# A change to a kernel

A Trainium2 kernel in Tile. Each change is traced through the code before it is run; then its result is given, and at the end why.

## The inputs

From the reference program:

~~~python
D_MODEL = 1024
BATCH = 1
SEQ = 512
DEPTH = 2
CHUNK = 64
N_MIXERS = 2
N_SB_LAYERS = (DEPTH + 1) // 2
N_TM_LAYERS = DEPTH // 2
SB_HEADS = 16
SB_HEAD_DIM = D_MODEL // SB_HEADS
SB_QBLOCK = 128
TM_CHUNK = 128
TM_GROUPS = 8
TM_GROUP_DIM = D_MODEL // TM_GROUPS
D_FF = -(-8 * D_MODEL // (3 * 256)) * 256
EPS = 1e-6
kernel_name = "hybrid_stickbreak_tokenmlp_swiglu"
_drawn_inputs = setup_inputs
def setup_inputs(seed: int = 0) -> dict:
    key = jax.random.key(seed)
    ks = jax.random.split(key, 24)
    D = D_MODEL
    def nrm(k, shape, s):
        return jax.random.normal(k, shape, jnp.float32) * s
    return {
        "x": nrm(ks[0], (BATCH, SEQ, D), 1.0),
        "c": nrm(ks[1], (BATCH, D), 1.0),
        "mix_ada_w": nrm(ks[2], (DEPTH, D, 3 * D), 0.5 * D ** -0.5),
        "mix_ada_b": nrm(ks[3], (DEPTH, 3 * D), 0.02),
        "mix_pre_g": 1.0 + nrm(ks[4], (DEPTH, D), 0.02),
        "mix_post_g": 1.0 + nrm(ks[5], (DEPTH, D), 0.02),
        "sb_w_qkv": nrm(ks[6], (N_SB_LAYERS, D, 3 * D), D ** -0.5),
        "sb_w_o": nrm(ks[7], (N_SB_LAYERS, D, D), D ** -0.5),
        "tm_w_in": nrm(ks[8], (N_TM_LAYERS, D, 2 * D), D ** -0.5),
        "tm_ln_g": 1.0 + nrm(ks[9], (N_TM_LAYERS, D), 0.02),
        "tm_w_s": nrm(ks[10], (N_TM_LAYERS, TM_GROUPS, TM_CHUNK, TM_CHUNK), TM_CHUNK ** -0.5),
        "tm_b_s": 1.0 + nrm(ks[11], (N_TM_LAYERS, TM_GROUPS, TM_CHUNK), 0.02),
        "tm_w_out": nrm(ks[12], (N_TM_LAYERS, D, D), D ** -0.5),
        "ffn_ada_w": nrm(ks[13], (DEPTH, D, 3 * D), 0.5 * D ** -0.5),
        "ffn_ada_b": nrm(ks[14], (DEPTH, 3 * D), 0.02),
        "ffn_pre_g": 1.0 + nrm(ks[15], (DEPTH, D), 0.02),
        "ffn_post_g": 1.0 + nrm(ks[16], (DEPTH, D), 0.02),
        "ffn_w_gate": nrm(ks[17], (DEPTH, D, D_FF), D ** -0.5),
        "ffn_w_up": nrm(ks[18], (DEPTH, D, D_FF), D ** -0.5),
        "ffn_w_down": nrm(ks[19], (DEPTH, D_FF, D), D_FF ** -0.5),
    }
def setup_inputs(seed=0):
    import zlib
    import numpy as np
    out = dict(_drawn_inputs(seed))
    spreads = {}
    factors = {'mix_pre_g': 5.84,
     'mix_post_g': 6.536,
     'tm_ln_g': 59.49,
     'tm_b_s': 52.241,
     'ffn_pre_g': 5.039,
     'ffn_post_g': 22.288}
    for name, (base, spread) in spreads.items():
        noise = np.random.default_rng([zlib.crc32(name.encode()), seed]).standard_normal(out[name].shape)
        drawn = base * np.exp(spread * noise) if base else spread * noise
        out[name] = __import__('jax').numpy.asarray(drawn.astype(out[name].dtype))
    for name, factor in factors.items():
        out[name] = (out[name] * factor).astype(out[name].dtype)
    return out
~~~

## The kernel

This version passes the check below. Parts that the changes do not touch are left out, as marked.

~~~python
from contextlib import ExitStack
import numpy as np
import concourse.bass as bass
import concourse.tile as tile
from concourse import mybir
from concourse._compat import with_exitstack
F32 = mybir.dt.float32
F32R = mybir.dt.float32r
AF = mybir.ActivationFunctionType
ALU = mybir.AluOpType
P = 128
T = 512
NT = T // P
D = 1024
KD = D // P
DFF = 2816
KF = DFF // P
# ... lines 18 to 20 left out
def trunk(ctx: ExitStack, tc: tile.TileContext, A: dict, out: bass.AP):
    nc = tc.nc
    consts = ctx.enter_context(tc.tile_pool(name="consts", bufs=1))
    wraw = ctx.enter_context(tc.tile_pool(name="wraw", bufs=2))
    wpool = ctx.enter_context(tc.tile_pool(name="wpool", bufs=5))
    adas = ctx.enter_context(tc.tile_pool(name="adas", bufs=1))
    npool = ctx.enter_context(tc.tile_pool(name="npool", bufs=2))
    small = ctx.enter_context(tc.tile_pool(name="small", bufs=4))
    s4 = ctx.enter_context(tc.tile_pool(name="s4", bufs=28))
    dram = ctx.enter_context(tc.tile_pool(name="dram", bufs=1, space=bass.MemoryType.DRAM))
    psum = ctx.enter_context(tc.tile_pool(name="psum", bufs=1, space=bass.MemoryType.PSUM))
    uid = [0]
    last_sqrt = [None]
    last_act = [None]
    def nm(s):
        uid[0] += 1
        return f"{s}_{uid[0]}"
    def slot(dt, name, a=2, b=512):
# ... lines 39 to 45 stand in the diff
            self.engine, self.prev, self.chain = engine, None, False
        def __getattr__(self, name):
            f = getattr(self.engine, name)
            def call(*a, **k):
                b = f(*a, **k)
                if self.chain and self.prev is not None:
                    order(b, self.prev)
# ... lines 53 to 59 stand in the diff
        pe["prev"] = b
    def order(b, before):
        tc.add_manual_dep(
            b.ins, before.ins.name,
# ... lines 64 to 66 left out
    def mm(o, l, r, start, stop, after=None):
        b = nc.tensor.matmul(o, l, r, start=start, stop=stop, skip_group_check=True)
        pe_op(b)
        if after is not None:
            order(b, after)
    last_tp = [None]
    def transpose(o, i):
        last_tp[0] = nc.tensor.transpose(o, i, ident)
        pe_op(last_tp[0])
    def mm3(o, lh, ll, rh, rl, start, stop):
# ... lines 77 to 84 stand in the diff
        else:
            act.activation(hi, src, AF.Copy)
        dve.tensor_tensor(lo, src, hi.bitcast(F32), ALU.subtract)
    stream = []
    got = []
# ... lines 90 to 92 left out
    raws = []
    def wload():
        src, a, b, key = stream[len(raws)]
        if src is None:
            raws.append(block_loads(key[1]))
            return
        raw = wraw.tile([P, a, b], F32, tag="raw", name=nm("raw"))
        load(raw[:], src)
        raws.append(raw)
    def wemit():
        n = len(got)
        src, a, b, key = stream[n]
# ... lines 105 to 111 left out
        raw = raws[n]
# ... lines 113 to 117 left out
    def wtile(a, b):
        turn[0] = (turn[0] + 1) % sum(c for _, c in wpools)
        pool = wpools[0][0] if turn[0] < wpools[0][1] else wpools[1][0]
        return (
            pool.tile([P, a, b], F32R, tag="wh", name=nm("wh")),
            pool.tile([P, a, b], F32R, tag="wl", name=nm("wl")),
        )
    def block_loads(idx):
        x = wraw.tile([P, KD, P], F32, tag="raw", name=nm("rawx"))
        y = fwork["raw"].tile([P, KD, P], F32, tag="raw2", name=nm("rawy"))
# ... lines 128 to 130 left out
    def blocks(xr, yr):
# ... lines 132 to 136 left out
        f13 = fp.tile([P, KD, P], F32, tag="f13", name=nm("f13"))
# ... lines 138 to 150 left out
        def half(t, i):
# ... lines 152 to 156 left out
    taken = [0]
    def wget(src, look=3):
        n = taken[0]
        taken[0] += 1
        while len(got) < min(n + 1 + look, len(stream)):
            wemit()
        assert stream[n][3] == src, (stream[n][3], src)
        return got[n]
    def wadd(key, a, b, *idx):
        ap = A[key]
# ... lines 167 to 176 stand in the diff
    for i in range(1, NPAIR):
        wadd("wqk", 8, P, i, 0)
        wadd("wqk", 8, P, i, 1)
    for k in range(KD):
        wadd("wo", 1, D, k)
    for l in range(2):
        for f in range(NH):
            wadd("wgu", 8, P, l, f, 0)
# ... lines 185 to 192 stand in the diff
            for hf in range(2):
                for j in range(4):
                    wadd("win_v", 2, 512, hf, j)
            for m in range(NU, KD):
                wadd("win_u", 8, P, m)
            for k in range(KD):
# ... lines 199 to 245 stand in the diff
            ]
            self.gen = self.run()
            self.todo = [(s, part, k) for _, _, s, part in self.parts for k in range(KD)]
            self.raws = []
# ... lines 250 to 263 stand in the diff
                        load(raw, A["ada"][s, part, k])
                        yield
                    else:
                        self.ahead(1 + (k + 1 < KD or name != self.parts[-1][0]))
                        raw = self.raws.pop(0)
                    ada_stt(acc, raw, k)
                    if not self.slots:
                        yield
            for name, at, s, part in self.parts:
                acc = ada[name, at]
# ... lines 274 to 277 left out
                for b in range(2):
                    c = slice(b * 512, (b + 1) * 512)
                    h = adas.tile([P, 512], F32R, tag="acch", name=nm("acch"))
                    l = adas.tile([P, 512], F32R, tag="accl", name=nm("accl"))
# ... lines 282 to 284 left out
                    ps = self.bank()
# ... lines 286 to 293 left out
        def step(self, n=1):
            while n and next(self.gen, self) is not self:
                n -= 1
            return n
    def rms(part, first=None):
        bias = epsb
        if first is not None:
            bias = small.tile([P, 1], F32, tag="ss", name=nm("ss"))
            dve.tensor_scalar(bias[:], first, 1.0 / D, EPS, ALU.mult, ALU.add)
        sd = small.tile([P, 1], F32, tag="sd", name=nm("sd"))
        last_sqrt[0] = act.activation(sd[:], part, AF.Sqrt, bias=bias[:], scale=1.0 / D)
        r = small.tile([P, 1], F32, tag="r", name=nm("r"))
        return sd, r
# ... lines 307 to 310 left out
    def hTk(hT, k, lo, n):
        h, l = hT[k // 2]
        return h[:, k % 2, lo : lo + n], l[:, k % 2, lo : lo + n]
# ... lines 314 to 318 left out
        halves = [slice(0, 512), slice(512, D)]
        sq = [small.tile([P, 1], F32, tag=f"sq{hf}", name=nm("sq")) for hf in range(2)]
        t = npool.tile([P, D], F32, tag="n", name=nm("t"))
        for hf, c in enumerate(halves):
# ... lines 323 to 325 left out
            dve.tensor_tensor(t[:, c], y[hf][:], ada["G", s][:, c], ALU.mult)
# ... lines 327 to 336 left out
        sx = small.tile([P, 1], F32, tag="sx", name=nm("sx"))
        act.activation(junk[:], x[:], AF.Square, accum_out=sx[:])
        sd, r1 = rms(sx[:])
        dve.tensor_tensor(t[:], x[:], ada["A", s], ALU.mult)
# ... lines 341 to 380 left out
    def x_load(tt):
        t = slot(F32, "x", 1, D)[:, 0, :]
        load(t, xd[tt][:] if tt in xd else A["x"][tt * P : (tt + 1) * P, :])
        return t
    def out_proj(s, nk, get_act, wkey, J, bg, hT, nxt=(), pre=None, S=None, steps=0, bg2=None):
        last = 0 if steps else 3
# ... lines 387 to 389 left out
        def step(k, tt, a, w, halves=(0, 1)):
            for hf in halves:
                if k == 0 or k == mid and tt == last:
                    y[tt][hf] = bank("y", "p" if tt == last else "b")
                mm3(
                    y[tt][hf][:],
                    a[0][:, tt * P : (tt + 1) * P], a[1][:, tt * P : (tt + 1) * P],
                    w[0][:, 0, hf * 512 : (hf + 1) * 512],
                    w[1][:, 0, hf * 512 : (hf + 1) * 512],
                    k == 0 or k == mid and tt == last, k == nk - 1 or k + 1 == mid and tt == last,
                )
# ... lines 401 to 420 left out
        tail = [
# ... lines 422 to 425 left out
        xs = {tt: x_load(tt) for tt in range(2)}
        xin = xs.get
        for tt in range(NT):
# ... lines 429 to 439 left out
        for n, tt in enumerate((2, 3)):
# ... lines 441 to 443 left out
        if nxt:
            evacs.append(nxt[2]())
            with tc.issue_after(last_sqrt[0].ins):
                for f in evacs:
                    f()
        if hT is not None:
            for f in late:
                f()
# ... lines 452 to 569 stand in the diff
    o8 = []
    with tc.tile_pool(name="att", bufs=1) as att, tc.tile_pool(name="att2", bufs=6) as att2:
        qk = {}
        own = [slice(0, 64), slice(64, P)]
        qlow = att.tile([P, 2, 2, T], F32R, name="qlow")
        for h in range(2):
            nc.gpsimd.memset(qlow[own[1 - h], :, h, :].bitcast(F32), 0.0)
        def evac_q(i, pq):
            q = slot(F32R, "q")
            for h in range(2):
                act.activation(q[own[h], h, :], pq[own[h], :], AF.Copy, scale=0.125)
            for h in range(2):
                dve.scalar_tensor_tensor(
                    qlow[own[h], i % 2, h, :], pq[own[h], :], 0.125,
# ... lines 584 to 590 stand in the diff
            for h in range(2):
                act.activation(kt[own[h], h, :], pk[own[h], :], AF.Copy)
            for h in range(2):
                dve.tensor_tensor(
                    kt[own[1 - h], h, :], pk[own[h], :], kt[own[h], h, :].bitcast(F32),
                    ALU.subtract,
                )
            qk[i].append(kt)
        early = {"y": {3: [None, None], 2: [None, None]}, "w": []}
        def filler():
            for i in range(1, NPAIR):
                for e, evac in enumerate((evac_q, evac_k)):
                    pb = bank("pqk", "p")
# ... lines 604 to 611 left out
            for tt, y in early["y"].items():
                tok = slice(tt * P, (tt + 1) * P)
                for k, w in enumerate(early["w"]):
                    for hf in range(2):
                        if k == 0:
                            y[hf] = bank("y", "p" if tt == 3 else "b")
                        c = slice(hf * 512, (hf + 1) * 512)
                        mm3(
                            y[hf][:], o8[k][:, 0, tok], o8[k][:, 1, tok],
                            w[0][:, 0, c], w[1][:, 0, c], k == 0, False,
                        )
                        yield
# ... lines 624 to 644 stand in the diff
            vhf = i // 4
            def layout(js):
                offs, N = {}, 0
                for j in js:
                    offs[j] = N
                    N += T - P * j
                return offs, N
            def scores(js):
                q, kt = qk[i]
                offs, N = layout(js)
                for h in range(2):
                    for j in js:
                        o, n = offs[j], T - P * j
                        js_ = slice(j * P, (j + 1) * P)
                        mm(
                            zb[h][:, o : o + n], q[:, h, js_], kt[:, h, j * P : T],
                            j == js[0], False,
                        )
                        mm(
                            zb[h][:, o : o + n], qlow[:, i % 2, h, js_], kt[:, h, j * P : T],
                            False, True,
# ... lines 666 to 688 stand in the diff
                n = 0
                for jj, js in blocks:
                    for j in js:
                        g, o = weights[j]
                        o += (jj - j) * P
# ... lines 694 to 700 stand in the diff
                    n = 0
                    for jj, js in blocks:
                        w = len(js) * P
                        for h in range(2):
                            mm(
                                av[own[h], js[0] * P : js[0] * P + w],
                                V[vhf][jj // 2][:, jj % 2, vc][:, own[h]],
                                turned[blocks, h][:, n : n + w],
                                blocks is LATE and n == 0, blocks is EARLY[1] and jj == 3,
                            )
                        n += w
            def finish():
                o = slot(F32R, "o")
# ... lines 714 to 727 stand in the diff
        cur = attend(0)
        for k in range(KD):
            if k % 2 == 0:
                wv = wget(("wv", 1, k // 2))
# ... lines 732 to 747 stand in the diff
            if more:
                cur = attend(i + 1)
            F = iter(zip(FILLS[i], SUMS[i]))
            def rest():
                n, sums = next(F)
                fill(n)
                bg.step(sums)
            for group, js in zip((LATE, *EARLY), (B31, B2, B0)):
# ... lines 756 to 758 left out
                if more:
                    cur[0](js)
                rest()
# ... lines 762 to 771 stand in the diff
        t = slot(F32R, "as")
        split(t[:, 0, :], t[:, 1, :], src)
        return t[:, 0, :], t[:, 1, :]
    jpool = ctx.enter_context(tc.tile_pool(name="jpool", bufs=1))
    junk = jpool.tile([P, D], F32, name="junk")
    fpool = ctx.enter_context(tc.tile_pool(name="fpool", bufs=2))
    fwork["pool"] = fpool
    class Ffn:
        def __init__(self, s, li, hT, S):
            self.s, self.li, self.hT, self.S = s, li, hT, S
            self.act = []
            self.ws = {}
# ... lines 784 to 787 left out
        def unit(self, f, lo, n, look=3):
# ... lines 789 to 806 left out
        def seven(self, f):
            W = wget(("blocks", (self.li, f - NH)), 1)
            R1, R2, R3 = [bank(n)[:, :256] for n in ("r1", "r2", "r3")]
            S = {n: (lambda k, t=self.S[n]: (t[0][:, k, :], t[1][:, k, :])) for n in "1234"}
# ... lines 811 to 820 left out
            lo, hi = slice(0, 256), slice(256, T)
            s1, u1, s5 = [e[:, i, :] for i in range(3)]
# ... lines 823 to 844 left out
        def run(self, bg0, bg, bg2, steps, nhT, nxt, nS=None):
            for f in range(NH):
                self.unit(f, 256, 256)()
            for f in range(NH, KF):
                self.seven(f)()
# ... lines 850 to 859 stand in the diff
        for k in range(KD):
            for c in range(0, n, 256):
                h, l = hB(hT, k, lo + c, 256)
                mm3(
# ... lines 864 to 881 left out
    def gmlp(bg, hT, nhT, nS, nxt):
        wsr = wraw.tile([P, KD, P], F32, tag="raw", name="wsr")
# ... lines 884 to 901 left out
        vb = [bank("v") for _ in range(NT)]
        for k in range(KD):
            if k % 2 == 0:
                wv = wget(("win_v", 0, k // 2))
# ... lines 906 to 908 left out
        for tt in range(NT):
            v_gelu(vb, tt, 0)
        vb = [bank("v") for _ in range(NT)]
# ... lines 912 to 918 left out
        tail = [wget(("win_v", 1, j)) for j in (2, 3)]
        st = small.tile([P, NT, 2, 6], F32, tag="bns", bufs=1, name=nm("bns"))
        mv = small.tile([P, NT, 2], F32, tag="mv", bufs=1, name=nm("mv"))
        for tt in range(NT):
# ... lines 923 to 928 left out
        sd = small.tile([P, NT], F32, tag="sd4", bufs=1, name=nm("sd4"))
# ... lines 930 to 932 left out
        for tt in range(NT):
# ... lines 934 to 959 left out
        def part(k):
# ... lines 961 to 994 left out
def _layout(i):
# ... lines 996 to 999 left out
    def blocks(a, b):
        return (
            np.concatenate([a[:, :, :4], b[:, :, 4:]], 2),
            np.concatenate([a[:, :, 4:], b[:, :, :4]], 2),
        )
    def slabs(w):
        return w.reshape(-1, P, 1, w.shape[1])
    def vhalf(w):
# ... lines 1008 to 1014 stand in the diff
    a["wo"] = slabs(i["sb_w_o"][0])
    gu = [(fout(i["ffn_w_gate"][l]), fout(i["ffn_w_up"][l])) for l in range(2)]
    a["wgu"] = np.stack([np.stack([g[:3], u[:3]], 1) for g, u in gu])
    a["wx"], a["wy"] = [np.stack(t) for t in zip(*[blocks(g[3:], u[3:]) for g, u in gu])]
    a["wdown"] = np.stack([slabs(i["ffn_w_down"][l]) for l in range(2)])
    a["win_u"] = fout(i["tm_w_in"][0][:, :D])
    a["win_v"] = vhalf(i["tm_w_in"][0][:, D:])
    a["wout"] = slabs(i["tm_w_out"][0])
    a["ws"] = i["tm_w_s"][0][:, ::-1, ::-1].transpose(2, 0, 1)
    a["bs"] = i["tm_b_s"][0][:, ::-1].reshape(1, D)
    ada, adab = [], []
    for l in range(2):
        for n in ("mix", "ffn"):
            w, b = i[n + "_ada_w"][l], i[n + "_ada_b"][l]
            ada.append(w.reshape(KD, P, 3, D).transpose(2, 0, 1, 3))
# ... lines 1030 to 1062 stand in the diff
    from concourse.bass_utils import run_bass_kernel_spmd
    i = {k: np.asarray(v) for k, v in inputs.items()}
    nc = bacc.Bacc("TRN2", target_bir_lowering=False, num_devices=1, dynamic_dma_scratch_size=1024)
    arrays, aps = {}, {}
    for k, v in _layout(i).items():
        arrays["in_" + k] = v
        aps[k] = nc.dram_tensor("in_" + k, v.shape, mybir.dt.from_np(v.dtype), kind="ExternalInput").ap()
# ... lines 1070 to 1074 left out
~~~

## The check

Each version is built for the chip and then run in the instruction-level simulator with its race detector on. The run must end, and the outputs must be finite and agree with the reference within bounds. A version can fail by a data race, a semaphore race, a deadlock, NaN or inf, wrong values, a read of memory that it has not written, or a refusal by the build. The simulator fills memory that was never written with NaN and refuses most reads of bytes that still belong to an earlier tile. Tile gives a tile its slot at its first write; tiles of one tag take their slots in the order in which the code first writes them, while other ready work may be reordered; a deadlock over slots is found when the kernel is built.

## Change 1, to the kernel above

~~~diff
--- before.py
+++ after.py
@@ -39,7 +39,6 @@
         return s4.tile([P, a, b], dt, tag="s4", name=nm(name))
     def bank(name, tag="b"):
         return psum.tile([P, 512], F32, tag=tag, bufs=6 if tag == "b" else 2, name=nm(name))
-    act = nc.scalar
     pe = {"prev": None, "chain": False}
     class Written:
         def __init__(self, engine):
@@ -53,7 +52,7 @@
                 self.prev = b
                 return b
             return call
-    dve = Written(nc.vector)
+    dve, act = Written(nc.vector), Written(nc.scalar)
     def pe_op(b):
         if pe["chain"] and pe["prev"] is not None:
             order(b, pe["prev"])
@@ -77,8 +76,8 @@
         mm(o, lh, rh, start, False)
         mm(o, lh, rl, False, False)
         mm(o, ll, rh, False, stop)
-    def load(dst, src):
-        nc.sync.dma_start(out=dst, in_=src)
+    def load(dst, src, queue=nc.sync):
+        queue.dma_start(out=dst, in_=src)
     def split(hi, lo, src, hi_dve=False):
         if hi_dve:
             dve.tensor_copy(hi, src)
@@ -167,10 +166,18 @@
         stream.append((ap[idx], a, b, (key,) + idx))
     NH = 3
     NU = 5
+    LAST = (
+        [("o", 0), ("o", 1), ("s", 2), ("o", 3), ("s", 4), ("o", 5), ("s", 6), ("o", 7), ("s", 8),
+         ("o", 9), ("o", 10)],
+        [("m", 2), ("o", 0), ("x", 2), ("s", 4), ("o", 1), ("s", 6), ("o", 3), ("s", 8), ("o", 5),
+         ("o", 7), ("o", 9), ("o", 10)],
+    )
+    NLAST = 3
     wadd("wv", 2, 512, 0, 0)
     wadd("wqk", 8, P, 0, 0)
+    wadd("wv", 2, 512, 0, 1)
     wadd("wqk", 8, P, 0, 1)
-    for j in range(1, 4):
+    for j in range(2, 4):
         wadd("wv", 2, 512, 0, j)
     for j in range(4):
         wadd("wv", 2, 512, 1, j)
@@ -185,8 +192,17 @@
             wadd("wgu", 8, P, l, f, 1)
         for f in range(NH, KF):
             stream.append((None, 0, 0, ("blocks", (l, f - NH))))
-        for f in range(KF):
-            wadd("wdown", 1, D, l, f)
+        if l == 0:
+            for f in range(KF):
+                wadd("wdown", 1, D, l, f)
+        else:
+            for half, items in enumerate(LAST):
+                for kind, j in items:
+                    if kind != "x":
+                        stream.append((
+                            A["wdown"][l, 2 * j : 2 * j + 2, :, 0, half * 512 : (half + 1) * 512]
+                            .rearrange("f p c -> p f c"), 2, 512, ("half", half, j),
+                        ))
         if l == 0:
             for m in range(NU):
                 wadd("win_u", 8, P, m)
@@ -199,47 +215,48 @@
                 wadd("wout", 1, D, k)
     st0 = tc.tile_pool(name="st0", bufs=1)
     stp = st0.__enter__()
-    def ada0_raw(b, q):
-        nk, n = (4, 256) if b < 2 else (2, 512)
-        raw = stp.tile([P, nk, n], F32, tag="ra", bufs=8, name=nm("ada0"))
-        load(raw[:], A["ada0s"][b, q] if b < 2 else A["ada0p"][b - 2, q])
+    def ada0_raw(k):
+        raw = stp.tile([P, 2, D + 2], F32, tag="ra", bufs=4, name=nm("ada0"))
+        if k:
+            load(raw[:], A["ada0w"][k])
+        else:
+            for i in range(2):
+                load(raw[:, i, :], A["ada0w"][k, :, i])
         return raw
-    cT = consts.tile([P, KD], F32, name="cT")
-    load(cT[:], A["c"])
-    x0, a0 = [], []
-    for tt in range(NT):
-        xt = slot(F32, "x0", 1, 1024)
-        load(xt[:, 0, :], A["x"][tt * P : (tt + 1) * P, :])
-        x0.append(xt[:, 0, :])
-        if tt == 0:
-            identt = consts.tile([P, P], F32, name="identt")
-            load(identt[:], A["consts"][:, 0, :])
-            cols = consts.tile([P, 4, KD], F32, name="cols")
-            load(cols[:], A["cols"])
-        elif tt == 3:
-            a0.extend(ada0_raw(0, q) for q in range(2))
+    pack = consts.tile([P, KD + P + 2 * KD], F32, name="pack")
+    load(pack[:], A["pack"])
+    cT, ident = pack[:, :KD], pack[:, KD : KD + P]
+    cols = pack[:, KD + P :].rearrange("p (a b) -> p a b", a=2)
+    x0 = [slot(F32, "x0", 1, 1024)[:, 0, :] for _ in range(NT)]
+    for tt, xt in enumerate(x0):
+        load(xt, A["x"][tt * P : (tt + 1) * P, :])
+    ra = {0: ada0_raw(0)}
     wload()
-    a1 = [ada0_raw(1, q) for q in range(2)]
+    ra[1] = ada0_raw(1)
     wload()
-    ident = identt[:]
+    ra[2] = ada0_raw(2)
+    raws.append(stp.tile([P, 2, 512], F32, name="rawv"))
+    load(raws[2][:], stream[2][0])
+    ra[3] = ada0_raw(3)
     ones_r = consts.tile([P, P], F32R, name="ones")[:]
+    scr = stp.tile([P, D + 2], F32, name="scr")
+    nc.gpsimd.memset(scr[:, D:], 1.0)
+    pe["chain"] = dve.chain = act.chain = True
     epsb = consts.tile([P, 1], F32, name="epsb")
     dve.memset(epsb[:], EPS)
-    oneb = consts.tile([P, 1], F32, name="oneb")
-    dve.memset(oneb[:], 1.0)
     sc = consts.tile([P, KD], F32, name="sc")
-    last_act[0] = act.activation(sc[:], cT[:], AF.Silu)
-    with tc.issue_after(last_act[0].ins):
-        nc.scalar.preload_act_table_set("sqrt_and_others")
-    lng = cols[:, 3, :]
+    act.activation(sc[:], cT, AF.Silu)
+    act.preload_act_table_set("sqrt_and_others")
+    lng = cols[:, 1, :]
     def ada_stt(acc, w, kk):
         dve.scalar_tensor_tensor(
             acc, w, sc[:, kk : kk + 1], acc, ALU.mult, ALU.add
         )
     ada = {}
     class Bg:
-        def __init__(self, *parts, slots=False):
+        def __init__(self, *parts, slots=False, queue=nc.sync):
             self.slots = slots
+            self.queue = queue
             self.bank = lambda: bank("adaps", "p")
             self.parts = [
                 (n, int(s), int(s) + (n != "G"), {"G": 2, "A": 1, "B": 0}[n]) for n, s in parts
@@ -250,14 +267,14 @@
         def ahead(self, n):
             while len(self.raws) < n:
                 raw = fwork["raw"].tile([P, D], F32, tag="raw2", name=nm("rawada"))[:]
-                load(raw, A["ada"][self.todo.pop(0)])
+                load(raw, A["ada"][self.todo.pop(0)], self.queue)
                 self.raws.append(raw)
         def run(self):
             for name, at, s, part in self.parts:
                 acc = slot(F32, name, 1, D)[:, 0, :]
                 ada[name, at] = acc
                 nc.gpsimd.memset(acc, 0.0)
-                load(acc[0:1, :], A["adab"][s, part])
+                load(acc[0:1, :], A["adab"][s, part], self.queue)
                 for k in range(KD):
                     if self.slots:
                         raw = slot(F32, "rawada", 1, D)[:, 0, :]
@@ -452,118 +469,163 @@
     def sqrt_table():
         with tc.issue_after(last_act[0].ins):
             nc.scalar.preload_act_table_set("sqrt_and_others")
-    bg = Bg("G0", "A0", "B0")
-    b1 = consts.tile([P, KD], F32, name="b1")
-    dve.tensor_scalar(b1[:], cols[:, 0, :], 1.0, None, ALU.add)
+    bg = Bg("G0", "A0", "B0", queue=nc.gpsimd)
     xhT = [slot(F32, "xhT") for _ in range(4)]
-    def norm0(tt):
-        xt = x0[tt]
+    def square0(tt, engine):
         junk = npool.tile([P, D], F32, tag="n", name=nm("junk"))
         sx = small.tile([P, 1], F32, tag="sx", name=nm("sx"))
-        act.activation(junk[:], xt, AF.Square, accum_out=sx[:])
-        sd, r1 = rms(sx[:])
+        if engine is act:
+            act.activation(junk[:], x0[tt], AF.Square, accum_out=sx[:])
+        else:
+            dve.scalar_tensor_tensor(
+                junk[:], x0[tt], 1.0, x0[tt], ALU.mult, ALU.mult, accum_out=sx[:]
+            )
+        return sx
+    def norm0(tt, sd, r1):
         dve.reciprocal(r1[:], sd[:])
-        dve.tensor_scalar(xt, xt, r1[:, 0:1], None, ALU.mult)
-    def turn0(tt):
-        xt = x0[tt]
-        for q in range(2):
-            ps = bank("tp0")
-            for k in range(4):
-                kk = q * 4 + k
-                transpose(ps[:, k * P : (k + 1) * P], xt[:, kk * P : (kk + 1) * P])
-            for k2 in range(2):
-                dst = xhT[q * 2 + k2][:, :, tt * P : (tt + 1) * P]
-                src = ps[:, k2 * 256 : (k2 + 1) * 256].rearrange("p (a b) -> p a b", a=2)
-                if q and tt < 2:
-                    dve.tensor_copy(dst, src)
-                else:
-                    act.activation(dst, src, AF.Copy)
+        dve.tensor_scalar(x0[tt], x0[tt], r1[:, 0:1], None, ALU.mult)
+    tps = {}
+    def turn0(tt, q):
+        ps = bank("tp0", "p" if q and tt > 1 else "b")
+        for k in range(4):
+            kk = q * 4 + k
+            transpose(ps[:, k * P : (k + 1) * P], x0[tt][:, kk * P : (kk + 1) * P])
+        tps[tt, q] = ps
+    def turned0(tt, q, engine):
+        ps = tps[tt, q]
+        for k2 in range(2):
+            dst = xhT[q * 2 + k2][:, :, tt * P : (tt + 1) * P]
+            src = ps[:, k2 * 256 : (k2 + 1) * 256].rearrange("p (a b) -> p a b", a=2)
+            if engine is dve:
+                dve.tensor_copy(dst, src)
+            else:
+                act.activation(dst, src, AF.Copy)
     hT = new_hT()
     V = [[slot(F32, "V") for _ in range(2)] for _ in range(2)]
     def v_step(vb, hf, k, w):
         for part in range(2):
             v_part(vb, k, w, part)
-    def v_part(vb, k, w, part):
-        for tt in range(NT):
-            h = hTk(hT, k, tt * P, P)[part]
-            for e in range(2 - part):
-                mm(
-                    vb[tt][:], h, w[e][:, k % 2, :], k == 0 and part + e == 0,
-                    k == KD - 1 and part == 1,
-                )
+    def v_part(vb, k, w, part, es=None):
+        for es in [es] if es else [range(2 - part)]:
+            for tt in range(NT):
+                h = hTk(hT, k, tt * P, P)[part]
+                for e in es:
+                    mm(
+                        vb[tt][:], h, w[e][:, k % 2, :], k == 0 and part + e == 0,
+                        k == KD - 1 and part == 1,
+                    )
     def v_evac(vb, hf):
         for tt in range(NT):
             act.activation(V[hf][tt // 2][:, tt % 2, :], vb[tt][:], AF.Copy)
-    onec = oneb[:, 0:1]
-    def ada0_sum(raws, n, nk, tag="acch"):
-        acc = adas.tile([P, 512], F32, tag=tag, name=nm("acc"))
-        nc.gpsimd.memset(acc[:, :n], 0.0)
-        for q, raw in enumerate(raws):
-            for k in range(nk):
-                ada_stt(acc[:, :n], raw[:, k, :], q * nk + k)
-        return acc
-    def cols0(acc, n):
-        ps = bank("ab0", "p")
-        for i in range(n):
-            mm(ps[:, i : i + 1], acc[:, i * P : (i + 1) * P], onec, True, True)
-        return ps
-    def h0(ps, i, k):
-        Ac = small.tile([P, 1], F32, tag="Ac", name=nm("Ac"))
-        Bc = small.tile([P, 1], F32, tag="Bc", name=nm("Bc"))
-        dve.tensor_scalar(
-            Ac[:], ps[:, i : i + 1], b1[:, k : k + 1], cols[:, 2, k : k + 1], ALU.add, ALU.mult
+    def ada_row(k, i):
+        if i == 0:
+            ab[k] = small.tile([P, 2], F32, tag="ab", name=nm("ab"))
+        w = ra[k][:, i, :]
+        dve.scalar_tensor_tensor(
+            w, w, 1.0, scr[:], ALU.mult, ALU.mult, accum_out=ab[k][:, i : i + 1]
         )
-        dve.tensor_scalar(Bc[:], ps[:, i + 1 : i + 2], cols[:, 1, k : k + 1], None, ALU.add)
+        if i == 1:
+            dve.tensor_scalar(ab[k][:, 0:1], ab[k][:, 0:1], cols[:, 0, k : k + 1], None, ALU.mult)
+    ab = {}
+    def high0(k):
         xk = xhT[k // 2][:, k % 2, :]
+        for o in (hTk(hT, k, 0, T)[0], xk):
+            last_act[0] = act.activation(
+                o, xk, AF.Identity, scale=ab[k][:, 0:1], bias=ab[k][:, 1:2]
+            )
+    def low0(k):
         h, l = hTk(hT, k, 0, T)
-        act.activation(h, xk, AF.Identity, scale=Ac[:], bias=Bc[:])
-        act.activation(xk, xk, AF.Identity, scale=Ac[:], bias=Bc[:])
-        dve.tensor_tensor(l, xk, h.bitcast(F32), ALU.subtract)
+        dve.tensor_tensor(l, xhT[k // 2][:, k % 2, :], h.bitcast(F32), ALU.subtract)
+    def qk0(e, *ks):
+        for k in ks:
+            h, l = hTk(hT, k, 0, T)
+            w = wqk0[e]
+            mm3((pq0, pk0)[e][:], w[0][:, k, :], w[1][:, k, :], h, l, k == 0, k == KD - 1)
     wv0, wqk0 = [], []
-    def qk0_step(k):
-        for w, pb in zip(wqk0, (pq0, pk0)):
-            h, l = hTk(hT, k, 0, T)
-            mm3(pb[:], w[0][:, k, :], w[1][:, k, :], h, l, k == 0, k == KD - 1)
+    scp = [bank("sc0") for _ in range(2)]
+    for k in range(KD):
+        mm(
+            scp[k // 4][:, k % 4 * P : (k % 4 + 1) * P],
+            sc[:, k : k + 1].to_broadcast([P, P]), ident, True, True,
+        )
+    r0 = {}
+    r0[0] = rms(square0(0, dve)[:])
+    norm0(0, *r0[0])
+    turn0(0, 0)
+    r0[1] = rms(square0(1, act)[:])
+    act.activation(scr[:, 0:512], scp[0][:], AF.Copy)
+    r0[2] = rms(square0(2, act)[:])
+    r0[3] = rms(square0(3, act)[:])
+    norm0(1, *r0[1])
+    turn0(1, 0)
+    dve.tensor_copy(scr[:, 512:D], scp[1][:])
+    for tt in range(2):
+        turn0(tt, 1)
+    norm0(2, *r0[2])
+    turn0(2, 0)
+    turn0(2, 1)
+    ada_row(0, 0)
+    norm0(3, *r0[3])
+    turn0(3, 0)
+    turn0(3, 1)
+    ada_row(0, 1)
     for tt in range(NT):
-        norm0(tt)
-        turn0(tt)
-    acc = ada0_sum(a0, 256, 4)
-    wv0.append(wget(("wv", 0, 0), 0))
-    a2 = [ada0_raw(2, q) for q in range(4)]
-    h0(cols0(acc, 2), 0, 0)
-    acc = ada0_sum(a1, 256, 4, "accl")
+        turned0(tt, 0, act)
+    w, raw = wtile(2, 512), raws[0]
+    wv0.append(w)
+    got.append(w)
+    taken[0] += 1
+    act.activation(w[0][:, 0, :], raw[:, 0, :], AF.Copy)
+    high0(0)
+    for tt in range(2):
+        turned0(tt, 1, act)
+    dve.tensor_tensor(w[1][:, 0, :], raw[:, 0, :], w[0][:, 0, :].bitcast(F32), ALU.subtract)
+    vb = [bank("v0") for _ in range(2)]
+    pq0, pk0 = bank("pq"), bank("pk")
+    vb += [bank("v0") for _ in range(2)]
+    for es in range(2):
+        v_part(vb, 0, w, 0, (es,))
+    ada_row(1, 0)
+    act.activation(w[0][:, 1, :], raw[:, 1, :], AF.Copy)
+    low0(0)
+    v_part(vb, 0, w, 1)
+    ada_row(1, 1)
+    dve.tensor_tensor(w[1][:, 1, :], raw[:, 1, :], w[0][:, 1, :].bitcast(F32), ALU.subtract)
     wqk0.append(wget(("wqk", 0, 0), 0))
-    vb = [bank("v0") for _ in range(NT)]
-    pq0, pk0 = bank("pq"), bank("pk")
-    v_part(vb, 0, wv0[0], 0)
-    h0(cols0(acc, 2), 0, 1)
-    v_part(vb, 0, wv0[0], 1)
-    wqk0.append(wget(("wqk", 0, 1), 0))
-    wload()
-    acc = ada0_sum(a2, 512, 2)
-    for b in range(1, 4):
-        if b > 1:
-            v_step(vb, 0, 2 * b - 2, wv0[b - 1])
-        qk0_step(2 * b - 2)
-        an = [ada0_raw(b + 2, q) for q in range(4)] if b < 3 else []
-        if b == 1:
-            v_step(vb, 0, 1, wv0[0])
-        ps = cols0(acc, 4)
-        h0(ps, 0, 2 * b)
-        wv0.append(wget(("wv", 0, b), 0))
-        h0(ps, 2, 2 * b + 1)
-        if b < 3:
-            wload()
-            acc = ada0_sum(an, 512, 2, ("acch", "accl")[b % 2])
-        if b > 1:
-            v_step(vb, 0, 2 * b - 1, wv0[b - 1])
-        qk0_step(2 * b - 1)
-    for k in (6, 7):
-        v_step(vb, 0, k, wv0[3])
-        qk0_step(k)
+    high0(1)
+    for k in range(1, KD):
+        if k < KD - 1:
+            ada_row(k + 1, 0)
+        low0(k)
+        if k == 3:
+            wqk0.append(wget(("wqk", 0, 1), 0))
+        if k < KD - 1:
+            ada_row(k + 1, 1)
+        if k in (3, 5):
+            wv0.append(wget(("wv", 0, k // 2 + 1), 0))
+        for j in {2: (4,), 3: (5, 6), 4: (7,)}.get(k, ()):
+            ra[j] = ada0_raw(j)
+        v_step(vb, 0, k, wv0[k // 2])
+        for j in range(k - (k == 1), k + 1):
+            qk0(0, j)
+        if k == 3:
+            qk0(1, 0, 1, 2, 3)
+        elif k > 3:
+            qk0(1, k)
+        if k == 1:
+            wv0.append(wget(("wv", 0, 1), 0))
+        if k < KD - 1:
+            high0(k + 1)
+        if k == 1:
+            for tt in range(2, NT):
+                turned0(tt, 1, act)
+        if k == 3:
+            table = act.preload_act_table_set("sigmoid_and_others")
+    pe["chain"] = dve.chain = act.chain = False
     cc = stp.tile([P, P], F32, name="cc")
-    load(cc[:], A["consts"][:, 2, :])
-    act.activation(ones_r, cc[:], AF.Copy)
+    load(cc[:], A["consts"][:, 1, :])
+    with tc.issue_after(last_act[0].ins):
+        act.activation(ones_r, cc[:], AF.Copy)
     st0.__exit__(None, None, None)
     fwork["raw"] = ctx.enter_context(tc.tile_pool(name="wraw2", bufs=2))
     v_evac(vb, 0)
@@ -584,7 +646,7 @@
                     q[own[h], h, :].bitcast(F32), ALU.mult, ALU.subtract,
                 )
             for h in range(2):
-                act.activation(q[own[1 - h], h, :], pq[own[h], :], AF.Copy, scale=0.125)
+                act.activation(q[own[1 - h], h, :], q[own[h], h, :].bitcast(F32), AF.Copy)
             qk[i] = [q]
         def evac_k(i, pk):
             kt = slot(F32R, "k")
@@ -624,21 +686,30 @@
         NEARLY = 4
         FIRST = (4, 4, 6)
         FILLS = ((2, 3, 2, 3, 2, 3, 1),) * 5 + (
-            (2, 2, 2, 2, 2, 2, 0), (1, 2, 1, 2, 1, 1, 0), (3, 0, 2, 0, 2, 1, 0),
+            (2, 2, 2, 2, 2, 2, 0), (4, 2, 1, 1, 0, 0, 0), (3, 0, 2, 0, 2, 1, 0),
         )
-        SUMS = ((0, 1, 0, 1, 0, 0, 0),) * 6 + ((1, 1, 1, 1, 1, 1, 0), (1, 0, 1, 0, 1, 1, 0))
+        SUMS = ((1, 0, 1, 0, 1, 0, 0),) * 6 + ((1, 1, 1, 1, 1, 1, 0), (1, 0, 1, 0, 1, 1, 0))
         fgen = filler()
-        def fill(n, at=None):
-            for j in range(n):
+        def fill(n):
+            for _ in range(n):
                 next(fgen, None)
-                if j == at:
-                    bg.step(1)
-        tri = att.tile([P, T + 4], F32, name="tri")
+        tri = att.tile([P, T + P], F32, name="tri")
         nc.gpsimd.memset(tri[:], 0.0)
-        nc.gpsimd.memset(tri[:, :1], 1.0)
-        load(tri[:, 1 : P + 1], A["consts"][:, 1, :])
-        left = att.tile([P, 2, T + 4], F32, name="left")
-        nc.gpsimd.memset(left[:], 1.0)
+        for j in range(2):
+            load(tri[:, j * P : (j + 1) * P], A["consts"][:, 0, :])
+        minus = att.tile([P, 1], F32, name="minus")
+        nc.gpsimd.memset(minus[:], -1.0)
+        def v_next(hf):
+            after = [npool.tile([P, 2, 512], F32, tag="n", name=nm("after")) for _ in range(2)]
+            nc.gpsimd.memset(after[1][96:P, 1, :], 0.0)
+            move = nc.gpsimd.dma_start
+            for n in range(2):
+                move(out=after[n][0 : P - 1, :, :], in_=V[hf][n][1:P, :, :])
+                move(out=after[n][P - 1 : P, 0, :], in_=V[hf][n][0:1, 1, :])
+            move(out=after[0][P - 1 : P, 1, :], in_=V[hf][1][0:1, 0, :])
+            def step_v(n):
+                dve.tensor_tensor(V[hf][n][:], after[n][:], V[hf][n][:], ALU.subtract)
+            return step_v
         def attend(i):
             weights = {}
             vc = slice(i % 4 * P, (i % 4 + 1) * P)
@@ -666,23 +737,19 @@
                         )
                 wide = js[0] != 2
                 g = att.tile(
-                    [P, 2, T + 4 if wide else 260], F32, tag=f"ga{wide}",
+                    [P, 2, N], F32, tag=f"ga{wide}",
                     bufs=3 if wide else 1, name=nm("ga"),
                 )
                 with tc.issue_after(table.ins):
                     for h in range(2):
                         last_act[0] = act.activation(g[:, h, :N], zb[h][:, :N], AF.Sigmoid, scale=-1.0)
+                m = 0 if len(js) == 2 else P
                 for h in range(2):
-                    for e, j in enumerate(js):
-                        o, n = offs[j], T - P * j
-                        dve.tensor_tensor_scan(
-                            left[:, h, o + 1 : o + e + 1 + n], g[:, h, o - e : o + n],
-                            tri[:, 1 - e : n + 1], 1.0, ALU.mult, ALU.max,
-                        )
-                M = N + len(js) - 1
-                dve.tensor_tensor(g[:, :, :M], left[:, :, :M], left[:, :, 1 : M + 1], ALU.subtract)
-                for e, j in enumerate(js):
-                    weights[j] = (g, offs[j] + e)
+                    dve.tensor_tensor_scan(
+                        g[:, h, :], g[:, h, :], tri[:, m : m + N], 1.0, ALU.mult, ALU.max,
+                    )
+                for j in js:
+                    weights[j] = (g, offs[j])
             turned = {}
             def flip(blocks, h):
                 ps = tw[h]
@@ -694,7 +761,7 @@
                         transpose(ps[:, n : n + P], g[:, h, o : o + P])
                         n += P
                 ar = att2.tile([P, T], F32, tag="ar", name=nm("ar"))
-                act.activation(ar[:, :n], ps[:, :n], AF.Copy)
+                act.activation(ar[:, :n], ps[:, :n], AF.Identity, bias=minus[:])
                 turned[blocks, h] = ar
             def values():
                 for blocks in (LATE, *EARLY):
@@ -714,14 +781,13 @@
                 o8.append(o)
                 split(o[:, 0, :], o[:, 1, :], av[:])
             return scores, flip, values, finish
-        with tc.issue_after(last_sqrt[0].ins):
-            table = nc.scalar.preload_act_table_set("sigmoid_and_others")
-        pe["chain"] = dve.chain = True
+        pe["chain"] = True
         evac_q(0, pq0)
         evac_k(0, pk0)
         B31, B2, B0 = (3, 1), (2,), (0,)
         LATE = ((2, (2,)), (3, (2, 3)))
         EARLY = ((0, (0,)), (1, (0, 1))), ((2, (0, 1)), (3, (0, 1)))
+        step_v = v_next(0)
         vb = [bank("v1") for _ in range(NT)]
         zb = [bank("z") for _ in range(2)]
         bg.bank = None
@@ -732,16 +798,20 @@
             v_step(vb, 1, k, wv)
             if k in (1, 4):
                 cur[0](B31 if k == 1 else B2)
-            bg.step(1)
+            if k >= 6:
+                step_v(k - 6)
+            if k < 6:
+                bg.step(1)
         v_evac(vb, 1)
         tw = [bank("tw") for _ in range(2)]
         av = bank("av")
         spare = bank("spare")
         bg.bank = lambda: spare
-        fill(6, 1)
+        dve.chain = act.chain = True
+        fill(6)
         cur[0](B0)
         for n in FIRST:
-            fill(n, 1)
+            fill(n)
         for i in range(NPAIR):
             scores, flip, values, finish = cur
             more = i + 1 < NPAIR
@@ -762,10 +832,14 @@
             values()
             finish()
             rest()
+            if i == 0:
+                step_v = v_next(1)
+            if i in (1, 2):
+                step_v(i - 1)
         for _ in fgen:
             bg.step(1)
         bg.step(99)
-        pe["chain"] = dve.chain = False
+        pe["chain"] = dve.chain = act.chain = False
     wpool2 = ctx.enter_context(tc.tile_pool(name="wpool2", bufs=1))
     wpools.append((wpool2, 1))
     def act_split(src):
@@ -850,10 +924,149 @@
                 if f % 3:
                     bg0.step(1)
             bg0.step(99)
+            if self.li == 1:
+                return self.last()
             out_proj(
                 self.s, KF, lambda k: act_split(self.act[k // 2][:, k % 2, :]),
                 lambda k: ("wdown", self.li, k), 4, bg, nhT, nxt, None, nS, steps, bg2,
             )
+        def last(self):
+            W, T, AS, SS = {}, {}, {}, {}
+            def prepare(half, kind, j):
+                if kind == "x":
+                    return
+                a = self.act[j]
+                raw = None
+                W[half, j] = w = wget(("half", half, j), 0)
+                AS[half, j] = slot(F32R, "as"), slot(F32R, "as")
+                split(AS[half, j][0][:], AS[half, j][1][:], a[:])
+                if kind == "o":
+                    return
+                raw = raws[taken[0] - 1][:].rearrange("p f (c n) -> p (f c) n", c=2)
+                t = fpool.tile([P, 4, 256], F32, tag="f13", name=nm("tf"))
+                dve.tensor_tensor(
+                    t[:, 0:2, :], raw[:, 0:4:3, :], raw[:, 1:2, :].to_broadcast([P, 2, 256]), ALU.add
+                )
+                dve.tensor_tensor(t[:, 2, :], t[:, 0, :], raw[:, 3, :], ALU.add)
+                dve.tensor_tensor(t[:, 3, :], t[:, 2, :], raw[:, 2, :], ALU.add)
+                T[half, j] = wtile(4, 256)
+                split(T[half, j][0][:], T[half, j][1][:], t[:])
+                if j in SS:
+                    return
+                lo, hi = slice(0, 256), slice(256, 512)
+                f = npool.tile([P, 4, 256], F32, tag="n", name=nm("sf"))
+                dve.tensor_tensor(f[:, 0, :], a[:, 0, lo], a[:, 0, hi], ALU.subtract)
+                dve.scalar_tensor_tensor(
+                    f[:, 1, :], f[:, 0, :], -1.0, a[:, 1, hi], ALU.mult, ALU.subtract
+                )
+                dve.tensor_tensor(
+                    f[:, 2:4, :], f[:, 1:2, :].to_broadcast([P, 2, 256]), a[:, :, lo], ALU.add
+                )
+                SS[j] = slot(F32R, "S", 4, 256), slot(F32R, "S", 4, 256)
+                split(SS[j][0][:], SS[j][1][:], f[:])
+            halves = [slice(0, 512), slice(512, D)]
+            begun = {}
+            def one(X, tt, c, a, w):
+                o = X[:, c]
+                mm(o, a[0], w[0], id(X) not in begun, False)
+                begun[id(X)] = X
+                mm(o, a[0], w[1], False, False)
+                mm(o, a[1], w[0], False, False)
+            def plain(X, half, j, tts):
+                for tt in tts:
+                    for f in range(2):
+                        c = slice(tt * P, (tt + 1) * P)
+                        one(
+                            X[tt], tt, slice(0, 512), [t[:, f, c] for t in AS[half, j]],
+                            [t[:, f, :] for t in W[half, j]],
+                        )
+            def seven(X, M, half, j, kinds):
+                def a(f, h):
+                    return lambda sub: [
+                        t[:, f, h * 256 + sub * P : h * 256 + (sub + 1) * P] for t in AS[half, j]
+                    ]
+                def s(n):
+                    return lambda sub: [t[:, n, sub * P : (sub + 1) * P] for t in SS[j]]
+                def b(f, c):
+                    return [t[:, f, c * 256 : (c + 1) * 256] for t in W[half, j]]
+                def u(n):
+                    return [t[:, n, :] for t in T[half, j]]
+                lo, hi = slice(0, 256), slice(256, 512)
+                if "m" in kinds:
+                    for m, at, w in (
+                        (0, a(0, 0), b(0, 0)), (1, s(1), u(2)), (2, s(2), u(0)), (3, s(0), u(1)),
+                    ):
+                        for sub in range(2):
+                            one(M[m], sub, (lo, hi)[sub], at(sub), w)
+                if "x" in kinds:
+                    for tt, c, at, w in (
+                        (0, lo, a(1, 0), b(1, 0)), (0, hi, s(3), b(1, 1)), (2, lo, a(1, 1), u(3)),
+                    ):
+                        for sub in range(2):
+                            one(X[tt + sub], sub, c, at(sub), w)
+            def joined(M):
+                K = [slot(F32, "K") for _ in range(2)]
+                m = [t[:].rearrange("p (s n) -> p s n", s=2) for t in M]
+                lo, hi = slice(0, 256), slice(256, 512)
+                e = fpool.tile([P, 3, 256], F32, tag="e", name=nm("s5"))[:, 0:2, :]
+                u1 = fpool.tile([P, 3, 256], F32, tag="e", name=nm("u1"))[:, 0:2, :]
+                act.activation(K[0][:, :, lo], m[0], AF.Copy)
+                act.activation(e, m[2], AF.Copy)
+                dve.tensor_tensor(u1, m[1], K[0][:, :, lo], ALU.add)
+                dve.tensor_tensor(K[1][:, :, lo], m[3], u1, ALU.add)
+                dve.tensor_tensor(K[0][:, :, hi], e, u1, ALU.subtract)
+                dve.tensor_tensor(K[1][:, :, hi], e, K[1][:, :, lo], ALU.subtract)
+                return [K[tt // 2][:, tt % 2, :] for tt in range(NT)]
+            items = [(half, *i) for half in range(2) for i in LAST[half]]
+            ready = 0
+            Y, sq = [], [[], []]
+            def ahead(n):
+                nonlocal ready
+                while ready < min(n + 3, len(items)):
+                    prepare(*items[ready])
+                    ready += 1
+            n = 0
+            for half in range(2):
+                X = [bank("X") for _ in range(NT)]
+                M = [bank("M", "b" if i < 2 else "p") for i in range(4)]
+                left = sum(k in "sx" for k, _ in LAST[half])
+                tail = items[-NLAST:] if half else []
+                while n < len(items) and items[n][0] == half and items[n] not in tail:
+                    ahead(n)
+                    _, kind, j = items[n]
+                    n += 1
+                    if kind == "o":
+                        plain(X, half, j, range(NT))
+                    else:
+                        seven(X, M, half, j, "mx" if kind == "s" else kind)
+                        left -= kind != "m"
+                        if left == 0:
+                            K = joined(M)
+                            left = -1
+                if half:
+                    break
+                for tt in range(NT):
+                    dve.tensor_tensor(K[tt], X[tt][:], K[tt], ALU.add)
+                    sq[0].append(small.tile([P, 1], F32, tag="sq0", name=nm("sq")))
+                    act.activation(junk[:, halves[0]], K[tt], AF.Square, accum_out=sq[0][tt][:])
+                    dve.tensor_tensor(K[tt], K[tt], ada["G", 3][:, halves[0]], ALU.mult)
+                Y = K
+            ahead(len(items))
+            sqrt_table()
+            xs = [x_load(tt) for tt in range(NT)]
+            for tt in range(NT):
+                for i in tail:
+                    plain(X, 1, i[2], (tt,))
+                x, c = xs[tt], halves[1]
+                dve.tensor_tensor(K[tt], X[tt][:], K[tt], ALU.add)
+                sq1 = small.tile([P, 1], F32, tag="sq1", name=nm("sq"))
+                act.activation(junk[:, c], K[tt], AF.Square, accum_out=sq1[:])
+                sd, r2 = rms(sq1[:], sq[0][tt][:])
+                dve.tensor_tensor(K[tt], K[tt], ada["G", 3][:, c], ALU.mult)
+                dve.reciprocal(r2[:], sd[:])
+                for c, y in zip(halves, (Y[tt], K[tt])):
+                    dve.scalar_tensor_tensor(x[:, c], y, r2[:, 0:1], x[:, c], ALU.mult, ALU.add)
+                    load(out[tt * P : (tt + 1) * P, c], x[:, c])
     u4 = []
     def u_unit(hT, m, lo, n, w):
         ub = bank("u")
@@ -1008,7 +1221,6 @@
         return w.reshape(4, 2, P, 2, 512).transpose(3, 0, 2, 1, 4)
     a = {}
     a["x"] = i["x"][0][::-1]
-    a["c"] = i["c"][0].reshape(KD, P).T
     wqkv = i["sb_w_qkv"][0]
     a["wqk"] = np.stack([fout(wqkv[:, :D]), fout(wqkv[:, D : 2 * D])], 1)
     a["wv"] = vhalf(wqkv[:, 2 * D :])
@@ -1030,33 +1242,25 @@
             adab.append(b.reshape(3, 1, D))
     a["ada"], a["adab"] = np.stack(ada), np.stack(adab)
     w = i["mix_ada_w"][0].reshape(KD, P, 3, KD, P)
-    t = np.stack([w[:, :, 1], w[:, :, 0]], 3)
-    s = t[:, :, :2].reshape(2, 4, P, 2, 256)
-    a["ada0s"] = s.transpose(3, 0, 2, 1, 4)
-    s = t[:, :, 2:].reshape(4, 2, P, 3, 512)
-    a["ada0p"] = s.transpose(3, 0, 2, 1, 4)
+    b0 = i["mix_ada_b"][0]
+    t = np.zeros((KD, P, 2, D + 2), np.float32)
+    for n in range(2):
+        part = w[:, :, 1 - n].reshape(D, KD, P)
+        t[:, :, n, :D] = part.transpose(1, 2, 0)
+        t[:, :, n, D] = b0[(1 - n) * D : (2 - n) * D].reshape(KD, P)
+    t[:, :, 0, D + 1] = 1.0
+    a["ada0w"] = t
     a["pre_g"] = np.stack([i["mix_pre_g"][0], i["ffn_pre_g"][0], i["mix_pre_g"][1], i["ffn_pre_g"][1]])
     a["post_g"] = np.stack(
         [i["mix_post_g"][0], i["ffn_post_g"][0], i["mix_post_g"][1], i["ffn_post_g"][1]]
     )
-    b0 = i["mix_ada_b"][0]
-    a["cols"] = np.stack(
-        [
-            b0[D : 2 * D].reshape(KD, P).T, b0[:D].reshape(KD, P).T,
-            i["mix_pre_g"][0].reshape(KD, P).T, i["tm_ln_g"][0].reshape(KD, P).T,
-        ],
-        1,
-    )
     r = np.arange(P)
     one = np.ones((P, P), np.float32)
-    a["consts"] = np.stack(
-        [
-            np.eye(P, dtype=np.float32),
-            np.where(r[:, None] >= r[None, :], one, 0 * one),
-            one,
-        ],
-        1,
-    )
+    cols = [
+        i["mix_pre_g"][0].reshape(KD, P).T, i["tm_ln_g"][0].reshape(KD, P).T,
+    ]
+    a["pack"] = np.concatenate([i["c"][0].reshape(KD, P).T, np.eye(P, dtype=np.float32), *cols], 1)
+    a["consts"] = np.stack([np.where(r[:, None] >= r[None, :], one, 0 * one), one], 1)
     return {k: f(v) for k, v in a.items()}
 def kernel(**inputs):
     import concourse.bacc as bacc
~~~

### Trace

1. Hunks in order.
- `act` becomes a `Written` wrapper, so ScalarE can be chained; `load` gains `queue`.
- `LAST`, `NLAST`; stream order becomes wv00, wqk00, wv01, wqk01; layer 1 `wdown` becomes `("half", half, j)` slabs [P,2,512].
- Start-up: `ada0_raw` [P,2,1026] tag `ra` bufs 4; `pack`; `rawv` as `raws[2]`; `scr` [P,1026]; PE, DVE and ACT chains on.
- `Bg` loads take a queue, `nc.gpsimd` for the first `bg`.
- Prologue rewritten: `square0`, `turn0`, `turned0`, `ada_row`, `high0`, `low0`, `qk0`; PSUM tags `b` (6) and `p` (2).
- `evac_q`: third copy reads `q`, not `pq`.
- `tri` [P,640], `minus`, `v_next` (tag `n`, shifts V by one token).
- Scan in place on `g`; `flip` adds bias −1; `step_v` calls; `act.chain` in attention.
- `Ffn.last`: seven-product down projection, writes `out`.
- Host: `ada0w`, `pack`, two-plane `consts`.

2. Modulation. `scr[:, 0:512]` and `scr[:, 512:D]` come from `scp`, where `sc[:, k]` broadcast against `ident` gives out[m,n] = sc[n,k], that is silu(c) at index 128k+n. The four `start=True` matmuls share a bank in disjoint columns and nothing accumulates, which the Trainium skill, PSUM — Partial Sum Buffer, states to be safe. Columns 1024 and 1025 are set to 1.0 by `memset(scr[:, D:], 1.0)`. Row 0 sums W·silu + b + 1, then times `cols[:, 0]` (pre_g); row 1 sums W·silu + b + 0. `lng = cols[:, 1, :]` matches the second host column block; `pack` is 8+128+16 wide on both sides. The arithmetic equals the old `h0`.

3. Prologue PSUM slots, tag `b`, by first write: `scp[0]`, `scp[1]`, (0,0), (1,0), (0,1), (1,1) fill six. (2,0) needs `scp[0]` freed: its ACT copy is written earlier. (2,1) and (3,1) take `p`. (3,0) needs `scp[1]`: `dve.tensor_copy(scr[:, 512:D], ...)` precedes `norm0(3)`. `vb[0..3]` are first written in `v_part(vb, 0, w, 0, (0,))`, after four `turned0(tt, 0, act)` and `turned0(0..1, 1)` have freed six banks. `pq0` and `pk0` take the remaining two. Are the `p` banks read in time? `turned0(2..3, 1)` runs at k == 1; it fills `xhT[2]`, `xhT[3]`, first read by `high0(4)` at k == 3. No cycle appears.

4. Tag `ra`, four slots. `ra[4]` is written at k == 2, after `ada_row(0, 1)`; `ra[5]`, `ra[6]` at k == 3 reuse the slots of 1 and 2; `ra[7]` at k == 4 reuses 3, last read at k == 2. `ada_row(5, 0)` at k == 4 follows its load. On `small` (4 slots per tag) `r0[0..3]` use exactly four `sd` and four `r`; `ab[4]` is written at k == 3, after `high0(0)`.

5. Stream indices. The two `wload()` calls give `raws[0]` (wv00) and `raws[1]` (wqk00); `raws[2]` is wv01 from `stream[2][0]`. The hand split appends `got[0]` and raises `taken` to 1. Takes follow: wqk00 (1), wv01 at k == 1 (2), wqk01 at k == 3 (3), wv02 at k == 3 (4), wv03 at k == 5 (5), matching the `wadd` order. Live weight pairs: wv00, wqk00, wv01, wqk01, wv02 make five in `wpool`; wv03 comes after wv00's last read at k == 1. `qk0(0, j)` covers 0,1 at k == 1 and then k; `qk0(1, ...)` covers 0..3, then 4..7. The body of `wemit` is left out.

6. Attention algebra. With L_s the running product of (1−β), weights are L_{s−1} − L_s, so the sum equals Σ (L_s − 1)(V_{s+1} − V_s) once the last shifted row is zero: masked positions have L = 1 and vanish. `after[n][0:127]` takes rows 1..127; row 127 of tile 0 takes tile 1 row 0, likewise 1→2 by the last `move`, 2→3 by n = 1. Row 127 of tile 3 is written only by `memset(after[1][96:P, 1, :], 0.0)`; the DMA overlap on rows 96..126 is a tracked write after write. Every byte of `after` is written. All moves are traced before `step_v` overwrites V.

7. Mask. For `B31`, offs are 0 and 128, N = 128+384 = 512, m = 0: mask, mask, zeros, so the second block restarts because column 0 of `r[:, None] >= r[None, :]` is all ones. `B2`: N = 256, `tri[:, 128:384]`; `B0`: `tri[:, 128:640]`, inside 640 columns. `step_v(0)`, `step_v(1)` for half 0 run at k = 6, 7, before any `values()`; for half 1 at i = 1, 2, before `vhf = 1` at i = 4. `evac_q` copies `q[own[h]]`, written two loops above with the 0.125 scale.

8. Tag `n` (2 slots) against the background sums. `v_next(0)` holds both slots until k = 7; `bg.step(1)` runs six times in that window, inside the first part's eight yields, so the reduction is not reached. `v_next(1)` holds them from i = 0 to i = 2. Steps: 6, then 3 per pair; parts yield about 24 times, reached near i = 5. Whether the reduction uses tag `n` is left out, and it starts after release in any case. Totals: 6+18+6+4 = 34. The changed `FILLS` row sums to 8, as the old one did.

9. `last`, coverage. Half 0 lists j = 0..10 once each; half 1 lists 2 (m then x), 0, 4, 1, 6, 3, 8, 5, 7, 9, 10. `left` is 4 in both halves; `joined` fires after j = 8. `begun` keeps each bank alive, so `id(X)` is unique, and the first matmul alone clears its bank. Other columns find bits clear and overwrite; `plain` covers all 512 columns, so `X[2][:, hi]` is written before the read.

10. Products. With A11 = a(0,0), A12 = a(1,0), A21 = a(0,1), A22 = a(1,1): f0 = A11−A21, f1 = A21−A11−A22, f2 = A21−A22, f3 = f1+A12. With raw rows B11, B12, B21, B22: t0 = B11+B12, t1 = B22+B12, t2 = t0+B22, t3 = t2+B21. C11 = m0 + A12·B21, correct. C21 = m3 + m1 + m0 + A22·t3: the B11 coefficient is A21−A11−A22+A11+A22 = A21; B12 gives 0; B21 gives A22; B22 gives 0, correct. C12 = f3·B22 + m2 − m1 − m0: B11 gives 0, B12 gives A11, B22 gives A12, correct. C22 = m2 − (m3+u1): B11 gives 0, B12 gives A21−A22−(f0+f1) = A21, B22 gives −(f0+f1) = A22, correct.

11. Slots in `last`. Half 0 takes six `b` and two `p`. Half 1 starts with ("m", 2) on freed M banks, while the `X` banks are freed by the adds. `raws[taken[0] - 1]` is read after `wget(..., 0)`; a later load into that slot waits on those reads. `s4` near the end of half 0: 11 `act`, `G`, up to 8 `S`, up to 6–8 `as`, 2 `K`, about 28–30 at trace level, though `act` slots are released only by `prepare` of half 1's items. Slots are given at first write and `as` pairs free as matmuls finish, so the minimum live set is 11+1+8+2+2 = 24, plus `xd` state left out. Weight pairs: look-ahead of three items, with T, can ask for five or six of six; ("m", 2) holds two until ("x", 2). The split of `wtile` turns between pools depends on unseen lines. ACT is unchained here.

12. Weighing. Algebra, first writes and bank use close on printed lines; no semaphore is hand-written. The open risks are a slot deadlock in `last` or under the three chains, and start-up space for `ra` (32,896 bytes) plus `rawv` and `scr`. The riskiest new access is `step_v` reading `after[1]` row 127, closed by the memset on `after[1][96:P, 1, :]`. The forecast is a pass.

Verdict before the run: it passes the check (chance of passing: 62 in 100).

### Result

The version passed the check. It also gave the right result on a Trainium2 chip.

## Why change 1 passed

A near version read memory that it had not written, or went out of bounds:

~~~text
RuntimeError: Attempt to read data for psum tensor M_1742_10981 (id: 272) accessed memory that's potentially conflicting with
  - M_1637_10415 (line 41, id: 264)
~~~

From that version to this one:

~~~diff
--- before.py
+++ after.py
@@ -966,9 +966,9 @@
                 split(SS[j][0][:], SS[j][1][:], f[:])
             halves = [slice(0, 512), slice(512, D)]
-            begun = set()
+            begun = {}
             def one(X, tt, c, a, w):
                 o = X[:, c]
                 mm(o, a[0], w[0], id(X) not in begun, False)
-                begun.add(id(X))
+                begun[id(X)] = X
                 mm(o, a[0], w[1], False, False)
                 mm(o, a[1], w[0], False, False)
~~~

The weakest place is the `start` flag in `one`: `id(X) not in begun`. Half 1 rebinds `X`, then builds new `M` tiles. `begun[id(X)] = X` keeps a reference to every bank already started, so no later tile object can receive an old id, and the first matmul of each new bank gets `start=True`.

The near version's `begun.add(id(X))` stored only the number. Once half 0's `X` list was dropped, a new `M` object could take one of its ids. Holding the tiles is all that the diff adds, and with it the refusal is gone, so an old id had been reused; the message does not name which. That tile's first matmul then ran with `start=False`, as an accumulate onto bytes it had not written. The message fits: `M_1742_10981` is read while the bytes still belong to `M_1637_10415`. This matches half 1 opening with `("m", 2)` in slots released by `joined(M)`.

The refusal is the simulator's rule on bytes of an earlier tile. The hardware rule is in the Trainium skill, PSUM — Partial Sum Buffer: a matmul without `first_mm` adds where the written-bit is set. Half 0's matmuls set those bits on all 512 columns of each `M` bank, so on a chip the old products would be added with no error raised (not run).

The trace in hindsight. Step 9 decided it: "`begun` keeps each bank alive, so `id(X)` is unique" names the line that the near version lacks. Step 12 ranked `step_v` reading `after[1]` row 127 as the riskiest access; the fault that a run showed lay at `begun`. Step 5 rested on the left-out lines of `wemit`, step 8 on the left-out lines of the reduction in `Bg.run`, and step 11 on the left-out first values of `turn` and `wpools` (the body of `wtile` is printed) and on `xd`. The build and the run settle the open doubts of steps 11 and 12: no slot deadlock in `last` or under the three chains, and the start-up tiles fit.

To carry over. Where a matmul's `start` flag is derived from `id()` of a PSUM tile, check that the bookkeeping holds a reference to the tile for as long as the id is consulted, above all across a loop that rebinds the bank lists.
